# A change to a kernel

A Trainium2 kernel in raw Bass. Each change is traced through the code before it is run; then its result is given, and at the end why.

## The inputs

From the reference program:

~~~python
D_MODEL = 1024
BATCH = 1
SEQ = 2048
DEPTH = 1
DEC_BATCH = 8
DEC_SEQ = 1
PAST_LEN = 4096
PAGE_SIZE = 128
D_MIX = D_MODEL
D_ATT = D_MIX // 2
D_POOL = D_MIX - D_ATT
N_HEADS = 8
V_DIM = D_ATT // N_HEADS
NOPE_DIM = 64
ROPE_DIM = 32
QK_DIM = NOPE_DIM + ROPE_DIM
Q_LORA = 256
KV_LORA = 128
ROPE_BASE = 10000.0
POOL_WINDOWS = (2, 4, 8, 16)
N_POOL_GROUPS = len(POOL_WINDOWS)
POOL_GROUP = D_POOL // N_POOL_GROUPS
POOL_PREV = max(POOL_WINDOWS) - 1
Q_BLOCK = 128
EPS = 1e-6
SM_SCALE = QK_DIM ** -0.5
OFF_Q = 0
OFF_KV = OFF_Q + Q_LORA
OFF_KR = OFF_KV + KV_LORA
OFF_GA = OFF_KR + ROPE_DIM
OFF_U = OFF_GA + D_ATT
OFF_GP = OFF_U + D_POOL
D_IN = OFF_GP + D_POOL
kernel_name = "hymba_mla_pool_decode_step"
_drawn_inputs = setup_inputs
def setup_inputs(seed: int = 0) -> dict:
    key = jax.random.key(seed)
    ks = jax.random.split(key, 32)
    n_pages = PAST_LEN // PAGE_SIZE
    n_pool_pages = (DEC_BATCH * n_pages * 5) // 4
    f32 = jnp.float32
    nrm = lambda k, shp, s=1.0: jax.random.normal(k, shp, f32) * s
    perm = jax.random.permutation(ks[7], n_pool_pages)[: DEC_BATCH * n_pages]
    return {
        "x_prompt": nrm(ks[0], (BATCH, SEQ, D_MODEL)),
        "x_sample": nrm(ks[1], (DEC_BATCH, DEC_SEQ, D_MODEL)),
        "c_prompt": nrm(ks[2], (BATCH, D_MODEL)),
        "c_sample": nrm(ks[3], (DEC_BATCH, D_MODEL)),
        "cache_ckv": nrm(ks[4], (DEPTH, n_pool_pages, PAGE_SIZE, KV_LORA)),
        "cache_krope": nrm(ks[5], (DEPTH, n_pool_pages, PAGE_SIZE, ROPE_DIM)),
        "state_pool": nrm(ks[6], (DEPTH, DEC_BATCH, POOL_PREV, D_POOL)),
        "page_table": perm.reshape(DEC_BATCH, n_pages).astype(jnp.int32),
        "ada_w": nrm(ks[8], (DEPTH, D_MODEL, 3 * D_MODEL), D_MODEL ** -0.5),
        "ada_b": nrm(ks[9], (DEPTH, 3 * D_MODEL), 0.02),
        "norm_w": 1.0 + nrm(ks[10], (DEPTH, D_MODEL), 0.02),
        "w_in": nrm(ks[11], (DEPTH, D_MODEL, D_IN), D_MODEL ** -0.5),
        "q_norm_w": 1.0 + nrm(ks[12], (DEPTH, Q_LORA), 0.02),
        "w_uq": nrm(ks[13], (DEPTH, Q_LORA, N_HEADS, QK_DIM), Q_LORA ** -0.5),
        "kv_norm_w": 1.0 + nrm(ks[14], (DEPTH, KV_LORA), 0.02),
        "w_uk": nrm(ks[15], (DEPTH, KV_LORA, N_HEADS, NOPE_DIM), KV_LORA ** -0.5),
        "w_uv": nrm(ks[16], (DEPTH, KV_LORA, N_HEADS, V_DIM), KV_LORA ** -0.5),
        "w_pool": nrm(ks[17], (DEPTH, N_POOL_GROUPS, POOL_GROUP, POOL_GROUP), POOL_GROUP ** -0.5),
        "b_pool": nrm(ks[18], (DEPTH, N_POOL_GROUPS, POOL_GROUP), 0.01),
        "pool_scale": 1.0 + nrm(ks[19], (DEPTH, D_POOL), 0.05),
        "w_out": nrm(ks[20], (DEPTH, D_MIX, D_MODEL), D_MIX ** -0.5),
        "final_norm_w": 1.0 + nrm(ks[21], (D_MODEL,), 0.02),
    }
def setup_inputs(seed=0):
    import zlib
    import numpy as np
    out = dict(_drawn_inputs(seed))
    spreads = {}
    factors = {'cache_ckv': 7.106,
     'cache_krope': 8.0,
     'norm_w': 3.021,
     'q_norm_w': 8.0,
     'kv_norm_w': 8.075,
     'b_pool': 8.0,
     'pool_scale': 3.213,
     'final_norm_w': 7.661}
    for name, (base, spread) in spreads.items():
        noise = np.random.default_rng([zlib.crc32(name.encode()), seed]).standard_normal(out[name].shape)
        drawn = base * np.exp(spread * noise) if base else spread * noise
        out[name] = __import__('jax').numpy.asarray(drawn.astype(out[name].dtype))
    for name, factor in factors.items():
        out[name] = (out[name] * factor).astype(out[name].dtype)
    return out
~~~

## The kernel

This version passes the check below. Parts that the changes do not touch are left out, as marked.

~~~python
from contextlib import ExitStack
import numpy as np
import concourse.bass as bass
from concourse import mybir
F32 = mybir.dt.float32
F32R = mybir.dt.float32r
BF16 = mybir.dt.bfloat16
I32 = mybir.dt.int32
U32 = mybir.dt.uint32
ALU = mybir.AluOpType
ACT = mybir.ActivationFunctionType
AX = mybir.AxisListType
P = 128
D = 1024
KC = D // P
S = 2048
NB = S // P
DB = 8
NC = DB + 1
H = 8
NOPE, ROPE, VD = 64, 32, 64
QK = NOPE + ROPE
QL, KVL = 256, 128
# ... lines 24 to 28 left out
OFF_KV, OFF_KR, OFF_GA = QL, QL + KVL, QL + KVL + ROPE
DIN = OFF_GA + DATT + 2 * DPOOL
LA = OFF_GA
LB = DIN - OFF_GA
OFF_U, OFF_GP = DATT, DATT + DPOOL
EPS = 1e-6
# ... lines 35 to 42 left out
class Map:
    def __init__(self, nc, start):
        self.nc, self.at = nc, start
    def __call__(self, name, shape, dt):
        size = {F32: 4, F32R: 4, BF16: 2, I32: 4, U32: 4}[dt]
        n = int(np.prod(shape[1:])) * size
        t = self.nc.alloc_sbuf_tensor_at(name, list(shape), dt, offset=self.at)
        self.at += (n + 31) // 32 * 32
        assert self.at <= 229344, (name, self.at)
        return t
def exists(n, count):
    return not isinstance(n, int) or 0 <= n < count
def stage_semaphore(nc, sems, name):
    sems.append(nc.alloc_semaphore(name))
    return sems[-1]
def release(nc, sems):
    nc.clear_and_free_semaphores(sems)
    nc.all_engine_barrier()
def peeled(eng, count, body, tail=1):
    body(0)
    with eng.Fori(1, count - tail) as i:
        body(i)
    for i in range(count - tail, count):
        body(i)
# ... lines 67 to 70 left out
def build(nc, t, o):
    x_blocks = t["x_prompt"].rearrange("a (n p) d -> p (a n) d", p=P)
# ... lines 73 to 75 left out
    mod_d = nc.dram_tensor("mod_scratch", (NC, 3 * D), F32, kind="Internal").ap()
# ... lines 77 to 81 left out
    keep = Map(nc, BASE)
# ... lines 83 to 87 left out
    rstd = keep("rstd", [P, NB], F32)
    coef_a = keep("coef_a", [P, KC, NC], F32)
    coef_b = keep("coef_b", [P, KC, NC], F32)
    vec_t = keep("vec_t", [P, 16], F32)
    lat_t = keep("lat_t", [P, 3, S], F32)
    after_lat = keep.at
    hs = [keep("hs_hi", [P, KC, P], F32R), keep("hs_lo", [P, KC, P], F32R)]
# ... lines 95 to 101 stand in the diff
        def psum(name, shape):
# ... lines 103 to 120 stand in the diff
        junk_s = m("junk_s", [DB, D], F32)
        hs32 = m("hs32", [P, KC, DB], F32)
        ps_mod = psum("ps_mod", [P, 6, 512])
        ps_c = psum("ps_c", [P, 512])
# ... lines 125 to 139 stand in the diff
        def _(sp):
            sp.dma_start(ident[:], t["c_ident"]).then_inc(const_in, 16)
            sp.dma_start(c_sb[0:DB, :], t["c_sample"]).then_inc(c_in, 16)
            sp.dma_start(c_sb[DB:NC, :], t["c_prompt"]).then_inc(c_in, 16)
            for k in range(KC):
                if k >= NA:
                    sp.wait_ge(ada_used, k - NA + 1)
                sp.dma_start(ada[:, k % NA, :], ada_rows[:, k, :]).then_inc(ada_in[k % NA], 16)
                if k == 0:
                    sp.dma_start(vecs[0:8, :], t["norm_w"].rearrange("a (c p) -> (a c) p", p=P)).then_inc(small_in, 16)
                    sp.dma_start(vecs[8:12, :], t["b_pool"][0]).then_inc(small_in, 16)
                    sp.dma_start(vecs[12:16, :], t["pool_scale"].rearrange("a (c p) -> (a c) p", p=P)).then_inc(small_in, 16)
                    sp.dma_start(bias[:], t["ada_b"].rearrange("a n -> (a n)").partition_broadcast(NC)).then_inc(small_in, 16)
                    sp.dma_start(masks[:, 0, :], t["c_mask_q"]).then_inc(masks_in, 16)
# ... lines 154 to 184 stand in the diff
            for part in hs:
                last = pool.memset(part[:].bitcast(F32), 0.0)
            last.then_inc(hs_zero, 1)
            pool.wait_ge(const_in, 16)
            pool.tensor_copy(identb[:], ident[:])
            pool.wait_ge(masks_in, 32)
            pool.tensor_copy(mask_q[:], masks[:, 0, :])
            pool.tensor_copy(mask_k[:], masks[:, 1, :])
            pool.wait_ge(wa_hi_ready, 1)
# ... lines 194 to 209 stand in the diff
                dve.tensor_tensor(mod[:, g * 512:(g + 1) * 512], ps_mod[0:NC, g, :], bias[:, g * 512:(g + 1) * 512],
                                  ALU.add).then_inc(mod_ready, 1)
            dve.wait_ge(vec_ready, 1)
            dve.wait_ge(mod_turned, 1)
            turned = ps_c[:, 0:2 * KC * NC].rearrange("p (k c n) -> p k c n", k=2, c=KC)
            dve.tensor_copy(coef_b[:], turned[:, 0])
            dve.scalar_tensor_tensor(out=coef_a[:], in0=turned[:, 1], scalar=1.0,
                                     in1=vec_t[:, 0:KC].unsqueeze(2).broadcast_to([P, KC, NC]),
                                     op0=ALU.add, op1=ALU.mult).then_inc(coef_ready, 1)
            dve.wait_ge(coef_ready, 1)
            dve.wait_ge(xs_turned, 1)
            xs_t = ps_t[:, 64:64 + KC * DB].rearrange("p (c b) -> p c b", c=KC)
            dve.tensor_tensor(hs32[:], xs_t, coef_a[:, :, 0:DB], ALU.mult).then_inc(hs_done, 1)
            dve.wait_ge(hs_done, 1)
            dve.tensor_tensor(hs32[:], hs32[:], coef_b[:, :, 0:DB], ALU.add).then_inc(hs_done, 1)
            dve.wait_ge(hs_done, 2)
            dve.wait_ge(hs_zero, 1)
# ... lines 227 to 236 stand in the diff
            pe.wait_ge(c_in, 32)
            for k in range(KC):
                last = pe.transpose(ps_c[:, k * NC:(k + 1) * NC], c_sb[:, k * P:(k + 1) * P], ident[0:NC, 0:NC])
            last.then_inc(c_turned, 1)
# ... lines 241 to 243 left out
            for k in range(KC):
                pe.wait_ge(ada_in[k % NA], 16 * (k // NA + 1))
                for g in range(6):
                    last = pe.matmul(ps_mod[0:NC, g, :], c_act[:, k, :], ada[:, k % NA, g * 512:(g + 1) * 512],
                                     start=(k == 0), stop=(k == KC - 1))
                last.then_inc(mod_summed if k == KC - 1 else ada_used, 1)
            pe.wait_ge(xs_scaled, 1)
            pe.wait_ge(vec_ready, 1)
            for k in range(KC):
                last = pe.transpose(ps_t[:, 64 + k * DB:64 + (k + 1) * DB], xs[:, k * P:(k + 1) * P], ident[0:DB, 0:DB])
            last.then_inc(xs_turned, 1)
            pe.wait_ge(mod_ready, 4)
# ... lines 256 to 263 stand in the diff
        ctx.callback(release, nc, sems)
        def psum(name, shape):
# ... lines 266 to 278 stand in the diff
        kn_w = m("kn_w", [P, KVL], F32)
        cosk = m("cosk", [P, NB, ROPE], F32)
        sink = m("sink", [P, NB, ROPE], F32)
        zs = m("zs_a", [DB, LA], F32)
        ps_x = psum("ps_x", [P, 2, 2, 512])
# ... lines 284 to 293 stand in the diff
        lat_out = [sem("lat_out0"), sem("lat_out1")]
        wb_hi, wb_lo = sem("wb_hi_ready"), sem("wb_lo_ready")
        zs_done, zs_ready, zs_out = sem("zs_done"), sem("zs_ready"), sem("zs_out")
        NP2 = NB // 2
# ... lines 298 to 305 stand in the diff
            sp.dma_start(sink[:], t["c_rope_rows"][1]).then_inc(tab_in, 16)
            def body(i):
                for b in range(2):
                    n = 2 * i + b
                    if exists(n + 2, NB):
                        sp.wait_ge(x_turned, n + 1)
                        sp.dma_start(xt[:, b, :], x_blocks[:, ds(n + 2, 1), :]).then_inc(x_in[b], 16)
# ... lines 313 to 324 stand in the diff
                    act.wait_ge(z_done, n - 1)
                act.activation(hb[0][:, b, :], h32[:, b, :], ACT.Copy).then_inc(h_hi, 1)
            def keep_lat(n, b):
                act.wait_ge(lat_turned, n + 1)
                act.activation(lat_t[:, :, ds(n * P, P)], ps_l[:, 0:3 * P].rearrange("p (c s) -> p c s", c=3),
                               ACT.Copy).then_inc(lat_kept, 1)
                act.dma_start(ckv_out[:, ds(n, 1), :], lat[:, b, OFF_KV:OFF_KR].unsqueeze(1)).then_inc(lat_out[b], 16)
                act.dma_start(kr_out[:, ds(n, 1), :], lat[:, b, OFF_KR:LA].unsqueeze(1)).then_inc(lat_out[b], 16)
# ... lines 333 to 342 stand in the diff
                    act.activation(junk[:, b, 0:QL], ps_z[:, b, 0:QL], ACT.Square, accum_out=stat[:, b, 0:1])
                    act.activation(junk[:, b, OFF_KV:OFF_KR], ps_z[:, b, OFF_KV:OFF_KR], ACT.Square,
                                   accum_out=stat[:, b, 1:2]).then_inc(ss_ready, 1)
                    if exists(n - 1, NB):
                        keep_lat(n - 1, 1 - b)
                    act.wait_ge(var_ready, n + 1)
# ... lines 349 to 359 stand in the diff
                act.wait_ge(lat_out[b], 16 * NB)
        @block.gpsimd
        def _(pool):
            def h_low(n, b):
                pool.wait_ge(h_hi, n + 1)
                pool.tensor_tensor(hb[1][:, b, :], h32[:, b, :], hb[0][:, b, :].bitcast(F32), ALU.subtract).then_inc(h_lo, 1)
            def body(i):
# ... lines 367 to 369 left out
                pool.wait_ge(wb_hi, i + 1)
                pool.tensor_tensor(wb[1][:, ds(i, 1), :], wraw[:].unsqueeze(1), wb[0][:, ds(i, 1), :].bitcast(F32),
                                   ALU.subtract).then_inc(wb_lo, 1)
                if exists(i + 1, KC):
                    pool.wait_ge(wb_lo, i + 1)
                    load_weights(i + 1)
            def load_weights(i):
                pool.dma_start(wraw[:].unsqueeze(1), w_in[:, ds(i, 1), LA:DIN]).then_inc(wb_in, 16)
            load_weights(0)
            h_low(0, 0)
            h_low(1, 1)
            peeled(pool, NP2, body)
        @block.vector
        def _(dve):
            def h_values(n, b):
                dve.wait_ge(x_turned, n + 1)
                if exists(n - 2, NB):
                    dve.wait_ge(h_lo, n - 1)
                for c in range(KC):
                    last = dve.tensor_scalar(h32[:, b, c * P:(c + 1) * P], ps_x[:, b, c // 4, (c % 4) * P:(c % 4 + 1) * P],
                                             coef_a[:, c, DB:NC], coef_b[:, c, DB:NC], ALU.mult, ALU.add)
                last.then_inc(h_ready, 1)
# ... lines 392 to 399 stand in the diff
                    if exists(n - 2, NB):
                        dve.wait_ge(lat_turned, n - 1)
                        dve.wait_ge(lat_out[b], 32 * i if b == 0 else 32 * i)
                    z = ps_z[:, b, :]
                    dve.tensor_tensor(lat[:, b, OFF_KR:LA], z[:, OFF_KR:LA], cosk[:, ds(n, 1), :].squeeze(1), ALU.mult)
                    dve.tensor_tensor(rot[:, b, 0:16], z[:, OFF_KR + 16:LA], sink[:, ds(n, 1), 0:16].squeeze(1), ALU.mult)
                    dve.tensor_tensor(rot[:, b, 16:32], z[:, OFF_KR:OFF_KR + 16], sink[:, ds(n, 1), 16:32].squeeze(1),
                                      ALU.mult).then_inc(step_done, 1)
                    dve.wait_ge(step_done, 2 * n + 1)
                    dve.tensor_tensor(lat[:, b, OFF_KR:LA], lat[:, b, OFF_KR:LA], rot[:, b, :], ALU.add)
                    dve.wait_ge(sd_ready, n + 1)
                    dve.reciprocal(stat[:, b, :], stat[:, b, :]).then_inc(step_done, 1)
                    dve.wait_ge(step_done, 2 * n + 2)
                    dve.scalar_tensor_tensor(out=lat[:, b, 0:QL], in0=z[:, 0:QL], scalar=stat[:, b, 0:1], in1=qn_w[:],
                                             op0=ALU.mult, op1=ALU.mult)
                    dve.scalar_tensor_tensor(out=lat[:, b, OFF_KV:OFF_KR], in0=z[:, OFF_KV:OFF_KR], scalar=stat[:, b, 1:2],
                                             in1=kn_w[:], op0=ALU.mult, op1=ALU.mult).then_inc(lat_ready, 1)
# ... lines 417 to 423 stand in the diff
        def _(pe):
            def turn_x(n, b):
                pe.wait_ge(x_scaled, n + 1)
                if exists(n - 2, NB):
                    pe.wait_ge(h_ready, n - 1)
                for c in range(KC):
                    last = pe.transpose(ps_x[:, b, c // 4, (c % 4) * P:(c % 4 + 1) * P], xt[:, b, c * P:(c + 1) * P], ident[:])
                last.then_inc(x_turned, 1)
# ... lines 432 to 438 left out
            def body(i):
                for b in range(2):
# ... lines 441 to 443 left out
                    pe.wait_ge(h_lo, n + 1)
                    if exists(n - 2, NB):
                        pe.wait_ge(lat_ready, n - 1)
                    for c in range(KC):
                        cols = slice(c * P, (c + 1) * P)
                        last = mm3(pe, ps_z[:, b, 0:LA], [hb[0][:, b, cols], hb[1][:, b, cols]],
# ... lines 450 to 455 left out
            peeled(pe, NP2, body)
            turn_lat(NB - 1, 1)
            for c in range(KC):
                last = mm3(pe, ps_s[:, 0:LA], [hs[0][:, c, :], hs[1][:, c, :]],
# ... lines 460 to 463 left out
    with ExitStack() as ctx:
        sems = []
        ctx.callback(release, nc, sems)
        def psum(name, shape):
            return ctx.enter_context(nc.psum_tensor("mix_" + name, shape, F32))
        def sem(name):
            return stage_semaphore(nc, sems, "mix_" + name)
        m = Map(nc, after_hs)
        u_ext = m("u_ext", [P, NG, PREV + T], F32)
        win = m("win", [P, 2, 2, PREV + T], F32)
        pooled = m("pooled", [P, NG, T], F32)
# ... lines 475 to 482 stand in the diff
        w_pool = m("w_pool", [P, NG, P], F32)
        count = m("count", [P, NG, 16], F32)
        early = m("early", [P, 16], F32)
        prev = m("prev", [PREV, DPOOL], F32)
        zs_b = xt[0:DB].rearrange("p b d -> p (b d)")[:, 0:LB]
# ... lines 488 to 492 left out
        x_in = [sem("x_in0"), sem("x_in1")]
        tab_in = sem("tab_in")
        x_scaled, x_turned, h_ready, h_hi, h_lo = (
            sem("x_scaled"), sem("x_turned"), sem("h_ready"), sem("h_hi"), sem("h_lo"))
# ... lines 497 to 507 left out
        block = ctx.enter_context(nc.Block())
        @block.sync
        def _(sp):
            for b in range(2):
                sp.dma_start(xt[:, b, :], x_blocks[:, b, :]).then_inc(x_in[b], 16)
# ... lines 513 to 515 left out
            def load_x(n, b):
                sp.wait_ge(x_turned, n - 1)
                sp.dma_start(xt[:, b, :], x_blocks[:, ds(n, 1), :]).then_inc(x_in[b], 16)
            def body(s, e):
# ... lines 520 to 522 left out
                for b in range(2):
                    sp.wait_ge(a_kept, 2 * s + b + 1)
                    sp.dma_start(gate_att_blocks[:, ds(2 * s + b, 1), :], gate_a[:, b, :].unsqueeze(1)).then_inc(a_out[b], 16)
                for g in range(NG):
                    sp.wait_ge(mixed_ready, 4 * s + g + 1)
                    sp.dma_start(pool_d[g][:, ds(s * T, T)], mixed[:, g, :]).then_inc(mixed_out[g], 16)
            for b in range(2):
                load_x(2 + b, b)
            peeled(sp, HALF, lambda i: [body(2 * i + e, e) for e in range(2)])
            sp.wait_ge(zs_ready, 3)
            sp.dma_start(zs_d[:, LA:DIN], zs_b).then_inc(zs_out, 16)
# ... lines 534 to 541 left out
        def _(act):
            def scale_x(n, b):
                act.wait_ge(x_in[b], 8 * (n - b) + 16)
                act.activation(xt[:, b, :], xt[:, b, :], ACT.Copy, scale=rstd[:, ds(n, 1)]).then_inc(x_scaled, 1)
            def h_high(s, e, b):
                act.wait_ge(h_ready, 2 * s + b + 1)
                if exists(s - 2, NS):
                    act.wait_ge(a_done, 2 * (s - 1))
                act.activation(hb[0][:, e, :, b * P:(b + 1) * P], h32[:].rearrange("p (c s) -> p c s", c=KC),
                               ACT.Copy).then_inc(h_hi, 1)
            def keep_u(s, g):
                act.wait_ge(u_done, 4 * s + g + 1)
                act.wait_ge(halo_ready, 4 * s + g + 1)
                act.activation(u_ext[:, g, PREV:], ps_u[:, g % 2, 0:T], ACT.Copy)
# ... lines 556 to 558 left out
            def body(s, e):
# ... lines 560 to 564 left out
                for b in range(2):
                    if exists(s + 2, NS):
                        scale_x(2 * s + 4 + b, b)
# ... lines 568 to 572 left out
            for b in range(2):
                scale_x(b, b)
            for b in range(2):
                h_high(0, 0, b)
            for b in range(2):
                scale_x(2 + b, b)
            peeled(act, HALF, lambda i: [body(2 * i + e, e) for e in range(2)])
        @block.gpsimd
        def _(pool):
            steps = [0]
            def h_low(s, e, b):
                pool.wait_ge(h_hi, 2 * s + b + 1)
                pool.tensor_tensor(hb[1][:, e, :, b * P:(b + 1) * P], h32[:].rearrange("p (c s) -> p c s", c=KC),
                                   hb[0][:, e, :, b * P:(b + 1) * P].bitcast(F32), ALU.subtract).then_inc(h_lo, 1)
            def window(s, g, done):
# ... lines 588 to 593 left out
                for level in range(g + 1):
# ... lines 595 to 599 left out
                    last = pool.tensor_tensor(dst, src[:, PREV + T - width:PREV + T],
                                              src[:, PREV + T - width - shift:PREV + T - shift], ALU.add)
# ... lines 602 to 614 left out
            peeled(pool, HALF, lambda i: [body(2 * i + e, e) for e in range(2)])
        @block.vector
        def _(dve):
            def h_values(n):
                dve.wait_ge(x_turned, n + 1)
                if exists(n - 1, NB):
                    dve.wait_ge(h_lo, n)
                for c in range(KC):
                    last = dve.tensor_scalar(h32[:, c * P:(c + 1) * P], ps_x[:, c // 4, (c % 4) * P:(c % 4 + 1) * P],
                                             coef_a[:, c, DB:NC], coef_b[:, c, DB:NC], ALU.mult, ALU.add)
                last.then_inc(h_ready, 1)
            def pooled_values(s, g, done):
# ... lines 627 to 630 left out
                first = isinstance(s, int) and s == 0
# ... lines 632 to 643 left out
            def mix(s, g):
# ... lines 645 to 647 left out
                dve.tensor_scalar(mixed[:, g, :], ps_y[:, g % 2, 0:T], vec_t[:, 8 + g:9 + g], vec_t[:, 12 + g:13 + g],
                                  ALU.add, ALU.mult).then_inc(y_step, 1)
# ... lines 650 to 664 left out
            peeled(dve, HALF, lambda i: [body(2 * i + e, e) for e in range(2)])
# ... lines 666 to 671 left out
        def _(pe):
            def turn_x(n, b):
                pe.wait_ge(x_scaled, n + 1)
                if exists(n - 1, NB):
                    pe.wait_ge(h_ready, n)
                for c in range(KC):
                    last = pe.transpose(ps_x[:, c // 4, (c % 4) * P:(c % 4 + 1) * P], xt[:, b, c * P:(c + 1) * P], ident[:])
                last.then_inc(x_turned, 1)
            def group(s, e, g):
# ... lines 681 to 684 left out
                for off, at in ((OFF_U, 0), (OFF_GP, T)):
                    cols = slice(off + g * P, off + (g + 1) * P)
                    for c in range(KC):
                        last = mm3(pe, ps_u[:, g % 2, at:at + T], [wb[0][:, c, cols], wb[1][:, c, cols]],
                                   [hb[0][:, e, c, :], hb[1][:, e, c, :]], c == 0, c == KC - 1)
                last.then_inc(u_done, 1)
            def body(s, e):
                pe.wait_ge(h_lo, 2 * s + 2)
# ... lines 693 to 697 left out
                for b in range(2):
                    if exists(s - 1, NS):
                        pe.wait_ge(a_kept, 2 * (s - 1) + b + 1)
                    for c in range(KC):
                        cols = slice(b * P, (b + 1) * P)
                        last = mm3(pe, ps_a[:, b, :], [hb[0][:, e, c, cols], hb[1][:, e, c, cols]],
                                   [wb[0][:, c, 0:DATT], wb[1][:, c, 0:DATT]], c == 0, c == KC - 1)
# ... lines 705 to 714 left out
            peeled(pe, HALF, lambda i: [body(2 * i + e, e) for e in range(2)])
# ... lines 716 to 734 left out
        I, j = tiles[k]
# ... lines 736 to 772 left out
    with ExitStack() as ctx:
        sems = []
        ctx.callback(release, nc, sems)
        def psum(name, shape):
            return ctx.enter_context(nc.psum_tensor("att_" + name, shape, F32))
        def sem(name):
            return stage_semaphore(nc, sems, "att_" + name)
# ... lines 780 to 830 left out
        def _(sp):
# ... lines 832 to 837 left out
            def store(h, I):
                sp.wait_ge(att_ready, NGRP * h + I + 1)
                sp.dma_start(att_groups[:, I, :, ds(h, 1), :].squeeze(2), att[:, I % 2]).then_inc(att_out[I % 2], 16)
# ... lines 841 to 856 left out
        def _(act):
            def prepare(g, slot, c):
                cols = slice(c * 512, (c + 1) * 512)
                act.wait_ge(k_done, NGRP * g + c + 1)
                act.activation(kk[slot][0][0:NOPE, cols], ps_k[0:NOPE, :], ACT.Copy).then_inc(k_hi_ready, 1)
                act.wait_ge(q32_ready, NGRP * g + c + 1)
                act.activation(q[slot][0][0:QK, cols], q32[0:QK, c % 2, :], ACT.Copy).then_inc(q_hi_ready, 1)
            def keep_max(g, slot, I):
                act.wait_ge(m_turned, NGRP * g + I + 1)
                act.activation(q[slot][0][QK:QK + 1, I * 512:(I + 1) * 512], ps_k[0:1, :], ACT.Copy).then_inc(m_kept, 1)
            def weights_high(g):
# ... lines 868 to 871 left out
                act.activation(wk[0][:, 0:NOPE], wk_raw[:], ACT.Copy).then_inc(wq_hi_ready, 1)
            def exponentials(h, k):
# ... lines 874 to 880 left out
                act.activation(ph[0][:, k % 4, 0:n], ps_s[:, k % 2, 0:n], ACT.Exp, scale=SCALE).then_inc(exp_done, 1)
            def values_high(g, slot):
                if exists(g - 2, H):
                    act.wait_ge(pv_done, NT * (g - 1))
                act.activation(vh[slot][0][:, 0:NB * VW].rearrange("p (n c) -> p n c", c=VW), v[:, :, ds(g, 1), :].squeeze(2),
                               ACT.Copy).then_inc(vh_hi_ready, 1)
            def keep_out(h, I):
# ... lines 888 to 890 left out
                act.activation(ot[0:VW, :], ps_o[0:VW, I % 2, :], ACT.Copy).then_inc(ot_ready, 1)
# ... lines 892 to 910 left out
            for c in range(NGRP):
                act.activation(lat_hi[:, :, c * 512:(c + 1) * 512], lat_t[:, :, c * 512:(c + 1) * 512],
                               ACT.Copy).then_inc(lat_hi_ready, 1)
                if c == 0:
                    act.wait_ge(wv_in, 16)
                    act.activation(wv[0][:], wv_raw[:], ACT.Copy).then_inc(wv_hi_ready, 1)
            act.wait_ge(filled, 1)
            for c in range(NGRP):
                cols = slice(c * 512, (c + 1) * 512)
                act.wait_ge(kr_turned, c + 1)
                act.activation(kr_cols[NOPE:QK, cols], (ps_s if c < 2 else ps_p)[0:ROPE, c % 2, :], ACT.Copy).then_inc(kr_copied, 1)
# ... lines 922 to 927 left out
            for what, n in first:
                if what == "values":
                    act.wait_ge(v_done, n + 1)
                    act.activation(v[:, n, :, 0:VD], ps_o[:, n % 2, :].rearrange("p (h d) -> p h d", h=H),
                                   ACT.Copy).then_inc(v_kept, 1)
# ... lines 933 to 939 left out
        def _(pool):
# ... lines 941 to 955 left out
            def values_low(g, slot):
                pool.wait_ge(vh_hi_ready, g + 1)
                hi, lo = (part[:, 0:NB * VW].rearrange("p (n c) -> p n c", c=VW) for part in vh[slot])
                pool.tensor_tensor(lo, v[:, :, ds(g, 1), :].squeeze(2), hi.bitcast(F32), ALU.subtract).then_inc(vh_ready, 1)
# ... lines 960 to 996 left out
        def _(dve):
            def prepare(g, slot, c):
# ... lines 999 to 1007 left out
                dve.tensor_tensor(q32[NOPE:QK, c % 2, :], q32[NOPE:QK, c % 2, :], rot[NOPE:QK, :], ALU.add).then_inc(q32_ready, 1)
# ... lines 1009 to 1029 left out
            def finish(h, I):
                dve.wait_ge(ot_turned, NGRP * h + I + 1)
                sums = ps_o[:, I % 2, 0:GRP * VW].rearrange("p (r c) -> p r c", r=GRP)
                dve.reciprocal(rec[:, I % 2, :].unsqueeze(2), sums[:, :, VD:VW]).then_inc(rec_ready, 1)
# ... lines 1034 to 1218 left out
    with ExitStack() as ctx:
        sems = []
        ctx.callback(release, nc, sems)
        def psum(name, shape):
            return ctx.enter_context(nc.psum_tensor("smp_" + name, shape, F32))
        def sem(name):
            return stage_semaphore(nc, sems, "smp_" + name)
# ... lines 1226 to 1230 left out
        junk = ms2("s_junk", [DB, OFF_KR], F32)
# ... lines 1232 to 1263 left out
        page_step, page_ready, ss_ready, var_ready, sd_ready, rot_step, lat_ready, kr_ready, silu_ready = (
            sem("page_step"), sem("page_ready"), sem("ss_ready"), sem("var_ready"), sem("sd_ready"), sem("rot_step"),
# ... lines 1266 to 1275 left out
        def _(sp):
# ... lines 1277 to 1294 left out
            sp.dma_start(o[5].rearrange("a b s k -> (a b s) k"), lat[:, OFF_KV:OFF_KR]).then_inc(out_done, 16)
            sp.dma_start(o[6].rearrange("a b s k -> (a b s) k"), lat[:, OFF_KR:LA]).then_inc(out_done, 16)
# ... lines 1297 to 1312 left out
        def _(act):
# ... lines 1314 to 1325 left out
            act.activation(junk[:, OFF_KV:OFF_KR], z[:, OFF_KV:OFF_KR], ACT.Square, accum_out=stat[:, 1:2]).then_inc(ss_ready, 1)
            act.wait_ge(var_ready, 1)
            act.activation(stat[:], stat[:], ACT.Sqrt).then_inc(sd_ready, 1)
            act.activation(z[:, LA:LA + DATT], z[:, LA:LA + DATT], ACT.Silu)
            act.activation(z[:, LA + OFF_GP:DIN], z[:, LA + OFF_GP:DIN], ACT.Silu).then_inc(silu_ready, 1)
            for n in range(KC):
                act.wait_ge(wo_in[n % NW], 16 * (n // NW + 1))
                act.activation(wo[0][:, n, :], wo_raw[:, n % NW, :], ACT.Copy).then_inc(wo_hi_ready, 1)
# ... lines 1334 to 1337 left out
        def _(dve):
# ... lines 1339 to 1352 left out
            dve.tensor_scalar(page_x[:], ps_o[:, DB:2 * DB], quarter[:], None, ALU.add).then_inc(page_ready, 1)
            dve.wait_ge(ss_ready, 1)
            dve.tensor_scalar(stat[:, 0:1], stat[:, 0:1], 1.0 / QL, EPS, ALU.mult, ALU.add)
            dve.tensor_scalar(stat[:, 1:2], stat[:, 1:2], 1.0 / KVL, EPS, ALU.mult, ALU.add).then_inc(var_ready, 1)
# ... lines 1357 to 1359 left out
            dve.tensor_tensor(rot[:, 0, 16:32], z[:, OFF_KR:OFF_KR + 16], tab[:, 1, 16:32], ALU.mult).then_inc(rot_step, 1)
            dve.wait_ge(rot_step, 1)
            dve.tensor_tensor(lat[:, OFF_KR:LA], lat[:, OFF_KR:LA], rot[:, 0, :], ALU.add).then_inc(rot_step, 1)
            dve.wait_ge(sd_ready, 1)
            dve.reciprocal(stat[:], stat[:]).then_inc(kr_ready, 1)
# ... lines 1365 to 1382 left out
            dve.tensor_tensor(wsum[:], wsum[:], u, ALU.add).then_inc(pool_dve, 1)
# ... lines 1384 to 1415 left out
            dve.tensor_tensor(mixed[:, DATT:], ps_a[0:DB, :], rows[:, 0, :], ALU.add).then_inc(pool_dve, 1)
# ... lines 1417 to 1423 left out
            dve.tensor_tensor(mixed[:, DATT:], mixed[:, DATT:], z[:, LA + OFF_GP:DIN], ALU.mult).then_inc(pool_dve, 1)
# ... lines 1425 to 1430 left out
        def _(pe):
# ... lines 1432 to 1438 left out
            pe.transpose(ps_m[0:ROPE, 3 * DB:4 * DB], lat[:, OFF_KR:LA], ident[0:DB, 0:DB]).then_inc(setup_pe, 1)
# ... lines 1440 to 1490 left out
        at = dict(zip(names, range(stride * NI + 2, UNITS)))
# ... lines 1492 to 1494 left out
    with ExitStack() as ctx:
        sems = []
        ctx.callback(release, nc, sems)
        def psum(name, shape):
            return ctx.enter_context(nc.psum_tensor("out_" + name, shape, F32))
        def sem(name):
            return stage_semaphore(nc, sems, "out_" + name)
# ... lines 1502 to 1525 left out
        junk = m("out_junk", [P, 2, D], BF16)
# ... lines 1527 to 1535 left out
        x_in = [sem("x_in0"), sem("x_in1")]
        gated, turned, hi_ready, lo_att, lo_pool = sem("gated"), sem("turned"), sem("hi_ready"), sem("lo_att"), sem("lo_pool")
        half_done, y_sum, ss_ready, var_ready, sd_ready, r_ready, y_ready = (
            sem("half_done"), sem("y_sum"), sem("ss_ready"), sem("var_ready"), sem("sd_ready"), sem("r_ready"), sem("y_ready"))
# ... lines 1540 to 1551 left out
        def _(sp):
            def load(n, b):
                sp.dma_start(ar[b][:].unsqueeze(1), att_blocks[:, ds(n, 1), :]).then_inc(r_in[b], 16)
                sp.dma_start(ga[b][:].unsqueeze(1), gate_att_blocks[:, ds(n, 1), :]).then_inc(r_in[b], 16)
                sp.dma_start(pc[b][:], pool_cols[:, :, ds(n * P, P)]).then_inc(r_in[b], 16)
            def load_x(n, b):
                sp.dma_start(xr[b][:].unsqueeze(1), x_blocks[:, ds(n, 1), :]).then_inc(x_in[b], 16)
# ... lines 1559 to 1569 left out
            sp.dma_start(gate[:], mod_d[DB, 2 * D:].partition_broadcast(P)).then_inc(tab_in, 16)
# ... lines 1571 to 1573 left out
            sp.dma_start(gs[:], mod_d[0:DB, 2 * D:]).then_inc(gs_in, 16)
            peeled(sp, DB, body)
            sp.wait_ge(y_sum, 3 * NB - 3)
            sp.dma_start(xr[0][0:DB, :], t["x_sample"].rearrange("b s d -> (b s) d")).then_inc(x_in[0], 16)
# ... lines 1578 to 1582 left out
        def _(act):
            def high(n, b):
# ... lines 1585 to 1588 left out
                act.activation(mh[b][:, GRP:, :], pc[b][:], ACT.Copy).then_inc(hi_ready, 1)
            def squares(n, b, rows):
                act.wait_ge(y_sum, 3 * n + 3)
                act.activation(junk[0:rows, b, :], y[b][0:rows, :], ACT.Square, accum_out=stat[0:rows, b:b + 1]).then_inc(ss_ready, 1)
            def root(n, b, rows):
                act.wait_ge(var_ready, n + 1)
                act.activation(stat[0:rows, b:b + 1], stat[0:rows, b:b + 1], ACT.Sqrt).then_inc(sd_ready, 1)
            def store(n, b):
                act.wait_ge(y_ready, n + 1)
                act.dma_start(y_blocks[:, ds(n, 1), :], y[b][:].unsqueeze(1)).then_inc(y_out[b], 16)
            def keep(s, j):
# ... lines 1600 to 1602 left out
                act.activation(crt[:] if ITEMS[j][0] == "r" else ckt[:, 0, :], ps_c[:, 0, :], ACT.Copy).then_inc(piece_kept[0], 1)
            def body(i, e):
                stride, at = sample_units(i)
                for u in range(UNITS):
# ... lines 1607 to 1619 left out
                    if u == at["exp"]:
# ... lines 1621 to 1623 left out
                        act.activation(pr[e][0:1, TPP, :], pr[e][0:1, TPP, :], ACT.Exp, scale=SCALE).then_inc(exp_ready, 1)
# ... lines 1625 to 1632 left out
        def _(pool):
# ... lines 1634 to 1636 left out
            def low(n, b):
                pool.wait_ge(hi_ready, n + 1)
                pool.tensor_tensor(ml[b][:, GRP:, :], pc[b][:], mh[b][:, GRP:, :].bitcast(F32), ALU.subtract).then_inc(lo_pool, 1)
# ... lines 1640 to 1654 left out
        def _(dve):
            def low(n, b):
                dve.wait_ge(hi_ready, n + 1)
                dve.tensor_tensor(ml[b][:, 0:GRP, :], ps_t[:].rearrange("p (c s) -> p c s", c=GRP),
                                  mh[b][:, 0:GRP, :].bitcast(F32), ALU.subtract).then_inc(lo_att, 1)
# ... lines 1660 to 1665 left out
            def add_x(n, b, rows):
                dve.wait_ge(x_in[b], 8 * (n - b) + 16)
                dve.wait_ge(y_sum, 3 * n + 2)
                dve.tensor_tensor(y[b][0:rows, :], y[b][0:rows, :], xr[b][0:rows, :], ALU.add).then_inc(y_sum, 1)
            def variance(n, b, rows):
                dve.wait_ge(ss_ready, n + 1)
                dve.tensor_scalar(stat[0:rows, b:b + 1], stat[0:rows, b:b + 1], 1.0 / D, EPS, ALU.mult, ALU.add).then_inc(var_ready, 1)
            def normalise(n, b, rows):
                dve.wait_ge(sd_ready, n + 1)
                dve.reciprocal(stat[0:rows, b:b + 1], stat[0:rows, b:b + 1]).then_inc(r_ready, 1)
# ... lines 1676 to 1687 left out
            def head_maxima(s, e):
# ... lines 1689 to 1691 left out
                dve.tensor_tensor(negm[:, e:e + 1], negm[:, e:e + 1], new_col[:, ds(s, 1)], ALU.max).then_inc(negm_ready, 1)
                dve.wait_ge(negm_ready, 2 * s + 2)
                dve.tensor_scalar(diag[:, e, :], ident[0:H, 0:H], negm[:, e:e + 1], -1.0, ALU.mult, ALU.mult).then_inc(diag_ready, 1)
            def shift(s, e):
# ... lines 1696 to 1702 left out
                dve.tensor_tensor(pr[e][0:1, TPP:TPP + 1, :], new_row[:, ds(s, 1), :], negb[0:1, e, :].unsqueeze(1),
                                  ALU.add).then_inc(shifted, 1)
            def denominators(s, e):
                dve.wait_ge(exp_ready, s + 1)
                dve.tensor_reduce(dsum[:, e, :], pr[e][:, 0:TPP, :].rearrange("p t h -> p h t"), AX.X, ALU.add).then_inc(dsum_ready, 1)
            def divide(s, e):
                dve.wait_ge(pv_done, s + 1)
                dve.reciprocal(rec[:, e, :], ps_o[:, H:2 * H]).then_inc(rec_ready, 1)
# ... lines 1711 to 1713 left out
            def body(i, e):
                stride, at = sample_units(i)
                for u in range(UNITS):
# ... lines 1717 to 1744 left out
                    if u == at.get("mix"):
                        dve.wait_ge(fin_pe, 1)
                        dve.tensor_tensor(mixed[:, 0:DATT], ps_c[0:DB, 0, :], z[:, LA:LA + DATT], ALU.mult).then_inc(fin_dve, 1)
# ... lines 1748 to 1920 left out
~~~

## The check

Each version is built for the chip and then run in the instruction-level simulator with its race detector on. The run must end, and the outputs must be finite and agree with the reference within bounds. A version can fail by a data race, a semaphore race, a deadlock, NaN or inf, wrong values, a read of memory that it has not written, or a refusal by the build. The simulator fills memory that was never written with NaN and refuses most reads of bytes that still belong to an earlier tile. The race detector takes semaphore waits and drains, with what follows from them, as order. Queue order serves between TensorE's matmuls and transposes, except in the row-tile case below; on another engine it does not order a compute instruction's write after an earlier compute instruction's read, whatever the distance. It also counts as data races, when nothing orders them, two engines on one PSUM bank and 32-partition quadrant, reads included; two matmuls from different row tiles of one tiling mode into one bank and quadrant; and two Pool instructions in which different Q7 cores both read or both write the same 16 partitions, the cores being counted from each operand's start partition. A wait on an engine's compute instruction covers its earlier compute instructions. Most reads of SBUF or PSUM bytes last written under another tensor's name are refused, padding included.

## Change 1, to the kernel above

~~~diff
--- before.py
+++ after.py
@@ -95,7 +95,36 @@
     after_hs = keep.at
     m = Map(nc, after_hs)
     wa = [m("wa_hi", [P, KC, LA], F32R), m("wa_lo", [P, KC, LA], F32R)]
-    after_wa = m.at
+    wb_at = m.at
+    xt_at = Map(nc, wb_at + 2 * KC * LB * 4)
+    xt = xt_at("lat_x", [P, 2, D], F32)
+    x_stat = xt_at("x_stat", [P, 2], F32)
+    x_junk = xt_at("x_junk", [P, D], BF16)
+    after_xt = xt_at.at
+    both_sems = []
+    x_in = [stage_semaphore(nc, both_sems, "x_in0"), stage_semaphore(nc, both_sems, "x_in1")]
+    x_squared, x_var_ready, x_sd_ready, rstd_ready, x_scaled, mod_out = (
+        stage_semaphore(nc, both_sems, name)
+        for name in ("x_squared", "x_var_ready", "x_sd_ready", "rstd_ready", "x_scaled", "mod_out"))
+    def square_x(act, n, b):
+        act.wait_ge(x_in[b], 16 * (n // 2 + 1) if isinstance(n, int) else 8 * (n - b) + 16)
+        if exists(n - 2, NB):
+            act.wait_ge(rstd_ready, n - 1)
+        if exists(n - 1, NB):
+            act.wait_ge(x_squared, n)
+        act.activation(x_junk[:], xt[:, b, :], ACT.Square, accum_out=x_stat[:, b:b + 1]).then_inc(x_squared, 1)
+    def x_variance(dve, n, b):
+        dve.wait_ge(x_squared, n + 1)
+        dve.tensor_scalar(x_stat[:, b:b + 1], x_stat[:, b:b + 1], 1.0 / D, EPS, ALU.mult, ALU.add).then_inc(x_var_ready, 1)
+    def x_rms(act, n, b):
+        act.wait_ge(x_var_ready, n + 1)
+        act.activation(x_stat[:, b:b + 1], x_stat[:, b:b + 1], ACT.Sqrt).then_inc(x_sd_ready, 1)
+    def x_rstd(dve, n, b):
+        dve.wait_ge(x_sd_ready, n + 1)
+        dve.reciprocal(rstd[:, bass.ds(n, 1)], x_stat[:, b:b + 1]).then_inc(rstd_ready, 1)
+    def scale_x(act, n, b):
+        act.wait_ge(rstd_ready, n + 1)
+        act.activation(xt[:, b, :], xt[:, b, :], ACT.Copy, scale=rstd[:, bass.ds(n, 1)]).then_inc(x_scaled, 1)
     with ExitStack() as ctx:
         sems = []
         ctx.callback(release, nc, sems)
@@ -103,18 +132,18 @@
             return ctx.enter_context(nc.psum_tensor("mod_" + name, shape, F32))
         def sem(name):
             return stage_semaphore(nc, sems, "mod_" + name)
-        NX = 3
-        xt = m("mod_x", [P, NX, D], F32)
+        m = Map(nc, wb_at)
+        low, m = m, Map(nc, after_xt)
         xs = m("mod_xs", [DB, D], F32)
-        wa_raw = m("wa_raw", [P, KC, LA], F32)
+        wa_raw = low("wa_raw", [P, KC, LA], F32)
         c_sb = m("c_sb", [NC, D], F32)
         c_act = m("c_act", [P, KC, NC], F32)
         vecs = m("vecs", [16, P], F32)
         bias = m("ada_b_rows", [NC, 3 * D], F32)
         mod = m("mod_rows", [NC, 3 * D], F32)
         NA = 5
-        ada = m("ada", [P, NA, 3 * D], F32)
-        ss = m("x_ss", [P, NB], F32)
+        ada = low("ada", [P, NA, 3 * D], F32)
+        assert low.at <= xt_at.at - 4 * D
         ss_s = m("xs_ss", [DB, 1], F32)
         rstd_s = m("xs_rstd", [DB, 1], F32)
         masks = m("masks_f32", [P, 2, P], F32)
@@ -125,15 +154,13 @@
         ps_t = psum("ps_t", [P, 512])
         const_in, masks_in, c_in, small_in, xs_in = sem("const_in"), sem("masks_in"), sem("c_in"), sem("small_in"), sem("xs_in")
         ada_in = [sem(f"ada_in{k}") for k in range(NA)]
-        x_in = [sem(f"x_in{k}") for k in range(NX)]
         wa_in = sem("wa_in")
         c_turned, c_ready, vec_turned, vec_ready = sem("c_turned"), sem("c_ready"), sem("vec_turned"), sem("vec_ready")
         ada_used, mod_summed, mod_ready, mod_turned = sem("ada_used"), sem("mod_summed"), sem("mod_ready"), sem("mod_turned")
-        x_squared, xs_squared, ss_zero, var_ready, sd_ready, rstd_ready = (
-            sem("x_squared"), sem("xs_squared"), sem("ss_zero"), sem("var_ready"), sem("sd_ready"), sem("rstd_ready"))
+        xs_squared, var_ready, sd_ready, xs_rstd_ready = sem("xs_squared"), sem("var_ready"), sem("sd_ready"), sem("xs_rstd_ready")
         wa_hi_ready, wa_lo_ready = sem("wa_hi_ready"), sem("wa_lo_ready")
-        hs_zero, xs_scaled, xs_turned, hs_done, coef_ready, mod_out = (
-            sem("hs_zero"), sem("xs_scaled"), sem("xs_turned"), sem("hs_done"), sem("coef_ready"), sem("mod_out"))
+        hs_zero, xs_scaled, xs_turned, hs_done, coef_ready = (
+            sem("hs_zero"), sem("xs_scaled"), sem("xs_turned"), sem("hs_done"), sem("coef_ready"))
         ada_rows = t["ada_w"].rearrange("a (c p) n -> p (a c) n", p=P)
         block = ctx.enter_context(nc.Block())
         @block.sync
@@ -154,31 +181,26 @@
                     sp.dma_start(masks[:, 1, :], t["c_mask_k"]).then_inc(masks_in, 16)
             sp.wait_ge(mod_ready, 6)
             sp.dma_start(mod_d, mod[:]).then_inc(mod_out, 16)
-            sp.wait_ge(mod_out, 16)
         @block.scalar
         def _(act):
             act.dma_start(xs[:], t["x_sample"].rearrange("b s d -> (b s) d")).then_inc(xs_in, 16)
             act.dma_start(wa_raw[:], w_in[:, :, 0:LA]).then_inc(wa_in, 16)
-            for n in range(NX):
+            for n in range(2):
                 act.dma_start(xt[:, n, :], x_blocks[:, n, :]).then_inc(x_in[n], 16)
             act.wait_ge(c_turned, 1)
             act.activation(c_act[:].rearrange("p c n -> p (c n)"), ps_c[:, 0:KC * NC], ACT.Silu).then_inc(c_ready, 1)
-            act.wait_ge(ss_zero, 1)
             act.wait_ge(xs_in, 16)
             act.activation(junk_s[:], xs[:], ACT.Square, accum_out=ss_s[:]).then_inc(xs_squared, 1)
             act.wait_ge(var_ready, 1)
             act.activation(ss_s[:], ss_s[:], ACT.Sqrt).then_inc(sd_ready, 1)
             act.wait_ge(wa_in, 16)
             act.activation(wa[0][:], wa_raw[:], ACT.Copy).then_inc(wa_hi_ready, 1)
-            for n in range(NB):
-                act.wait_ge(x_in[n % NX], 16 * (n // NX + 1))
-                act.activation(xt[:, n % NX, :], xt[:, n % NX, :], ACT.Square,
-                               accum_out=ss[:, n:n + 1]).then_inc(x_squared, 1)
-                if n >= 1 and n - 1 + NX < NB:
-                    act.wait_ge(x_squared, n)
-                    act.dma_start(xt[:, (n - 1) % NX, :], x_blocks[:, n - 1 + NX, :]).then_inc(x_in[(n - 1) % NX], 16)
-            act.wait_ge(var_ready, 2)
-            act.activation(ss[:], ss[:], ACT.Sqrt).then_inc(sd_ready, 1)
+            for n in range(2):
+                square_x(act, n, n)
+            for n in range(2):
+                x_rms(act, n, n)
+            for n in range(2):
+                scale_x(act, n, n)
         @block.gpsimd
         def _(pool):
             pool.memset(ones[:], 1.0)
@@ -194,16 +216,18 @@
             pool.tensor_tensor(wa[1][:], wa_raw[:], wa[0][:].bitcast(F32), ALU.subtract).then_inc(wa_lo_ready, 1)
         @block.vector
         def _(dve):
-            dve.memset(ss[:], 0.0)
-            dve.memset(ss_s[:], 0.0).then_inc(ss_zero, 1)
             dve.wait_ge(vec_turned, 1)
             dve.tensor_copy(vec_t[:], ps_t[:, 0:16]).then_inc(vec_ready, 1)
             dve.wait_ge(xs_squared, 1)
             dve.tensor_scalar(ss_s[:], ss_s[:], 1.0 / D, EPS, ALU.mult, ALU.add).then_inc(var_ready, 1)
             dve.wait_ge(sd_ready, 1)
-            dve.reciprocal(rstd_s[:], ss_s[:]).then_inc(rstd_ready, 1)
-            dve.wait_ge(rstd_ready, 1)
+            dve.reciprocal(rstd_s[:], ss_s[:]).then_inc(xs_rstd_ready, 1)
+            dve.wait_ge(xs_rstd_ready, 1)
             dve.tensor_scalar(xs[:], xs[:], rstd_s[:], None, ALU.mult).then_inc(xs_scaled, 1)
+            for n in range(2):
+                x_variance(dve, n, n)
+            for n in range(2):
+                x_rstd(dve, n, n)
             dve.wait_ge(small_in, 64)
             dve.wait_ge(mod_summed, 1)
             for g in range(6):
@@ -227,10 +251,6 @@
             dve.tensor_copy(hs[0][:, :, 0:DB], hs32[:]).then_inc(hs_done, 1)
             dve.wait_ge(hs_done, 3)
             dve.tensor_tensor(hs[1][:, :, 0:DB], hs32[:], hs[0][:, :, 0:DB].bitcast(F32), ALU.subtract).then_inc(hs_done, 1)
-            dve.wait_ge(x_squared, NB)
-            dve.tensor_scalar(ss[:], ss[:], 1.0 / D, EPS, ALU.mult, ALU.add).then_inc(var_ready, 1)
-            dve.wait_ge(sd_ready, 2)
-            dve.reciprocal(rstd[:], ss[:]).then_inc(rstd_ready, 1)
         @block.tensor
         def _(pe):
             pe.wait_ge(const_in, 16)
@@ -256,8 +276,8 @@
             for k in range(2 * KC):
                 last = pe.transpose(ps_c[:, k * NC:(k + 1) * NC], mod[:, k * P:(k + 1) * P], ident[0:NC, 0:NC])
             last.then_inc(mod_turned, 1)
-    wb_at = Map(nc, after_wa)
-    wb = [wb_at("wb_hi", [P, KC, LB], F32R), wb_at("wb_lo", [P, KC, LB], F32R)]
+    wb_map = Map(nc, wb_at)
+    wb = [wb_map("wb_hi", [P, KC, LB], F32R), wb_map("wb_lo", [P, KC, LB], F32R)]
     ds = bass.ds
     with ExitStack() as ctx:
         sems = []
@@ -266,13 +286,13 @@
             return ctx.enter_context(nc.psum_tensor("lat_" + name, shape, F32))
         def sem(name):
             return stage_semaphore(nc, sems, "lat_" + name)
-        m = Map(nc, wb_at.at)
-        xt = m("lat_x", [P, 2, D], F32)
+        ctx.callback(release, nc, both_sems)
+        m = Map(nc, after_xt)
         h32 = m("lat_h32", [P, 2, D], F32)
         hb = [m("lat_h_hi", [P, 2, D], F32R), m("lat_h_lo", [P, 2, D], F32R)]
         wraw = m("lat_wraw", [P, LB], F32)
         lat = m("lat_rows", [P, 2, LA], F32)
-        junk = m("lat_junk", [P, 2, OFF_KR], BF16)
+        junk = x_junk[:, 0:2 * OFF_KR].rearrange("p (b k) -> p b k", b=2)
         stat = m("lat_stat", [P, 2, 2], F32)
         rot = m("lat_rot", [P, 2, ROPE], F32)
         qn_w = m("qn_w", [P, QL], F32)
@@ -284,10 +304,9 @@
         ps_z = psum("ps_z", [P, 2, 512])
         ps_l = psum("ps_l", [P, 512])
         ps_s = psum("ps_s", [P, 512])
-        x_in = [sem("x_in0"), sem("x_in1")]
         tab_in, wb_in = sem("tab_in"), sem("wb_in")
-        x_scaled, x_turned, h_ready, h_hi, h_lo = (
-            sem("x_scaled"), sem("x_turned"), sem("h_ready"), sem("h_hi"), sem("h_lo"))
+        x_turned, h_ready, h_hi, h_lo = (
+            sem("x_turned"), sem("h_ready"), sem("h_hi"), sem("h_lo"))
         z_done, ss_ready, var_ready, sd_ready, step_done = (
             sem("z_done"), sem("ss_ready"), sem("var_ready"), sem("sd_ready"), sem("step_done"))
         lat_ready, lat_turned, lat_kept = sem("lat_ready"), sem("lat_turned"), sem("lat_kept")
@@ -298,8 +317,6 @@
         block = ctx.enter_context(nc.Block())
         @block.sync
         def _(sp):
-            for b in range(2):
-                sp.dma_start(xt[:, b, :], x_blocks[:, b, :]).then_inc(x_in[b], 16)
             sp.dma_start(qn_w[:], t["q_norm_w"].rearrange("a n -> (a n)").partition_broadcast(P)).then_inc(tab_in, 16)
             sp.dma_start(kn_w[:], t["kv_norm_w"].rearrange("a n -> (a n)").partition_broadcast(P)).then_inc(tab_in, 16)
             sp.dma_start(cosk[:], t["c_rope_rows"][0]).then_inc(tab_in, 16)
@@ -313,12 +330,10 @@
             peeled(sp, NP2, body)
             sp.wait_ge(zs_ready, 1)
             sp.dma_start(zs_d[:, 0:LA], zs[:]).then_inc(zs_out, 16)
+            sp.wait_ge(mod_out, 16)
             sp.wait_ge(zs_out, 16)
         @block.scalar
         def _(act):
-            def scale_x(n, b):
-                act.wait_ge(x_in[b], 16 * (n // 2 + 1) if isinstance(n, int) else 8 * (n - b) + 16)
-                act.activation(xt[:, b, :], xt[:, b, :], ACT.Copy, scale=rstd[:, ds(n, 1)]).then_inc(x_scaled, 1)
             def h_high(n, b):
                 act.wait_ge(h_ready, n + 1)
                 if exists(n - 2, NB):
@@ -333,10 +348,15 @@
             def body(i):
                 for b in range(2):
                     n = 2 * i + b
+                    if exists(n - 1, NB) and exists(n + 3, NB):
+                        act.wait_ge(ss_ready, n)
                     if exists(n + 3, NB):
-                        scale_x(n + 3, 1 - b)
+                        square_x(act, n + 3, 1 - b)
                     if exists(n + 2, NB):
                         h_high(n + 2, b)
+                    if exists(n + 3, NB):
+                        x_rms(act, n + 3, 1 - b)
+                        scale_x(act, n + 3, 1 - b)
                     act.wait_ge(z_done, n + 1)
                     if exists(n - 2, NB):
                         act.wait_ge(var_ready, n - 1)
@@ -349,11 +369,11 @@
                     act.activation(stat[:, b, :], stat[:, b, :], ACT.Sqrt).then_inc(sd_ready, 1)
                 act.wait_ge(wb_in, 16 * i + 16)
                 act.activation(wb[0][:, ds(i, 1), :], wraw[:].unsqueeze(1), ACT.Copy).then_inc(wb_hi, 1)
-            scale_x(0, 0)
-            scale_x(1, 1)
             h_high(0, 0)
             h_high(1, 1)
-            scale_x(2, 0)
+            square_x(act, 2, 0)
+            x_rms(act, 2, 0)
+            scale_x(act, 2, 0)
             peeled(act, NP2, body, tail=2)
             keep_lat(NB - 1, 1)
             for b in range(2):
@@ -392,8 +412,12 @@
             def body(i):
                 for b in range(2):
                     n = 2 * i + b
+                    if exists(n + 3, NB):
+                        x_variance(dve, n + 3, 1 - b)
                     if exists(n + 2, NB):
                         h_values(n + 2, b)
+                    if exists(n + 3, NB):
+                        x_rstd(dve, n + 3, 1 - b)
                     dve.wait_ge(ss_ready, n + 1)
                     dve.tensor_scalar(stat[:, b, 0:1], stat[:, b, 0:1], 1.0 / QL, EPS, ALU.mult, ALU.add)
                     dve.tensor_scalar(stat[:, b, 1:2], stat[:, b, 1:2], 1.0 / KVL, EPS, ALU.mult, ALU.add).then_inc(var_ready, 1)
@@ -417,7 +441,9 @@
             dve.wait_ge(tab_in, 64)
             h_values(0, 0)
             h_values(1, 1)
-            peeled(dve, NP2, body)
+            x_variance(dve, 2, 0)
+            x_rstd(dve, 2, 0)
+            peeled(dve, NP2, body, tail=2)
             dve.wait_ge(zs_done, 1)
             dve.tensor_copy(zs[:], ps_s[0:DB, 0:LA]).then_inc(zs_ready, 1)
         @block.tensor
@@ -475,8 +501,8 @@
         gate_p = m("gate_p", [P, NG, T], F32)
         mixed = m("mixed", [P, NG, T], F32)
         gate_a = m("gate_a", [P, 2, DATT], F32)
-        assert m.at <= after_wa
-        m = Map(nc, wb_at.at)
+        assert m.at <= wb_at
+        m = Map(nc, wb_map.at)
         hb = [m("mix_h_hi", [P, 2, KC, T], F32R), m("mix_h_lo", [P, 2, KC, T], F32R)]
         xt = m("mix_x", [P, 2, D], F32)
         h32 = m("mix_h32", [P, D], F32)
~~~

### Trace

1. The hunks, in order.
- SBUF: `xt` ("lat_x", [P,2,D]), `x_stat` and `x_junk` sit above `wb` and span the mod and lat stages. `both_sems` holds `x_in`, `x_squared`, `x_var_ready`, `x_sd_ready`, `rstd_ready`, `x_scaled`, `mod_out`. Five helpers are new.
- Mod map: `wa_raw` and `ada` move to `low` at `wb_at`, the rest to `after_xt`; `ss` goes; a new assert.
- Mod semaphores: `ss_zero` goes, `xs_rstd_ready` is new.
- Mod SP drops `wait_ge(mod_out, 16)`; mod ACT handles blocks 0 and 1 only.
- Mod DVE drops both memsets, gains `x_variance` and `x_rstd` for 0 and 1, and drops the `ss` tail.
- `wb_map` is a rename.
- Lat stage: releases `both_sems`; `junk` becomes a view of `x_junk`; local `x_in` and `x_scaled` go.
- Lat SP drops two loads and waits on `mod_out`.
- Lat ACT and DVE gain the chain for n+3 and a prologue for block 2; DVE gets `tail=2`.
- Mix stage: renamed offsets.

2. Space. LA = 416, LB = 1536. `wb` takes 2·8·1536·4 = 98304 bytes. `low` holds 13312 + 5·12288 = 74752. `xt_at.at` is `wb_at` + 98304 + 8192 + 32 + 2048 = `wb_at` + 108576, so the bound is `wb_at` + 104480 and the assert holds; `low` also ends below `xt`. The lat map grows by 32 + 2048 − 1536 = 544 bytes. BASE and the first `keep` tensors are left out, so no total can be formed. Mod tensors above `after_xt` take about 39 KiB, less than the lat tensors there (h32, hb, wraw, cosk, sink and lat alone exceed 38 KB, with `zs`, `qn_w` and others on top), so the two are of similar size.

3. The removed memsets. Does `accum_out=ss_s[:]` or `x_stat` need zeros first? `lat_stat` and the out stage's `stat` take `accum_out` with no printed memset, and a lat slot is written again after holding a reciprocal, which is right only if the output overwrites. The Trainium skill, VectorE: DVE Perf Modes, describes an accumulator output as a separate read of the accumulator into its destination; for ScalarE the skill does not say. The reuse of `lat_stat` supports overwriting. The removed `act.wait_ge(ss_zero, 1)` guarded only those memsets.

4. Mod stage, deadlock. ACT: `square_x` 0 waits `x_in[0]` ≥ 16; `square_x` 1 waits `x_in[1]` ≥ 16 and `x_squared` ≥ 1, which orders the two `x_junk` writes. DVE's `x_variance` waits `x_squared` 1 and 2, ACT's `x_rms` waits `x_var_ready` 1 and 2, `x_rstd` waits `x_sd_ready` 1 and 2, `scale_x` waits `rstd_ready` 1 and 2. DVE reaches this after `sd_ready` ≥ 1, which ACT gives earlier. PE needs `c_ready` and `xs_scaled`, both given before the new code. No cycle forms. At stage end `x_in` is 16 each and the five chain semaphores are 2.

5. `mod_out`. The DMA reads `mod` ("mod_rows") in SBUF, and the wait on it moves to the end of lat SP. `mod_out` is now outside `sems`. Offsets from `after_xt` in the mod stage: `xs` 0–4096, `c_sb` 4096–8192, `c_act` 288 bytes to 8480, `vecs` 512 to 8992, `bias` 12288 to 21280, `mod` 21280–33568, on partitions 0–8. In the lat stage: `h32` 0–8192, `lat_h_hi` 8192–16384, `lat_h_lo` 16384–24576, `wraw` 24576–30720, `lat` 30720–34048. So `lat_h_lo`, `wraw` and `lat_rows` overlap `mod`.

6. What orders that DMA's read before these writes? Lat Pool begins with `load_weights(0)`, `pool.dma_start(wraw[:]...)`, with no wait at all; it writes bytes 24576–30720 on all partitions, inside `mod`. `h_low(1, 1)` writes `hb[1][:, 1, :]` at 20480–24576, also overlapping, after only `h_hi` ≥ 2. The sole wait on `mod_out` is `sp.wait_ge(mod_out, 16)` after `zs_ready`, at the end of the stage. Between lie the block's end, `clear_and_free_semaphores` and `all_engine_barrier()`. SP issued the DMA before the barrier, but the Trainium skill, DMA: Bandwidth & Descriptors, states that the completion semaphore is the ordering a kernel has, and that nothing orders DMAs across the 16 engines. An engine barrier says that SP has issued, not that the transfer has read its source. Whether the barrier also drains DMA queues is not printed, and the Trainium skill does not say; every printed stage ends with explicit waits (`zs_out`, `lat_out`, formerly `mod_out`). On the printed lines the read of `mod` and the write of `wraw` are unordered.

7. `xt` loads. SP loads n+2 into slot b after `x_turned` ≥ n+1; the transpose waited `x_scaled` ≥ n+1, which covers the square's read. `x_in[0]` for block 2: 16·2 = 32, one load from mod ACT plus one. Block 7, slot 1: 8·6+16 = 64, four loads. Block 15: 16·8 = 128. The counts agree.

8. Lat prologue. ACT: `h_high` 0 and 1, then `square_x(2)` waits `x_in[0]` 32, `rstd_ready` 1, `x_squared` 2. DVE: `h_values` 0 and 1, `x_variance(2)` at `x_squared` 3, `x_rstd(2)` at `x_sd_ready` 3. This closes, provided PE turns blocks 0 and 1 first; those lines are left out.

9. Lat loop. At n=0 ACT squares block 3, which needs `x_turned` ≥ 2; DVE takes variance 3, then `h_values(2)` needing `x_turned` 3 from `x_scaled` 3, given in the prologue; ACT takes `h_high(2)` after `z_done`; root, reciprocal and scale of 3 follow in alternation. At n=7 the same holds with block 10. With `tail=2`, the loop runs i = 1..5 (n+3 ≤ 14); n=12 handles block 15 and n=13 skips 16. `x_stat` slot reuse is closed by `wait_ge(rstd_ready, n - 1)`.

10. The shared `x_junk`. `junk` slot 0 is columns 0–384, slot 1 is 384–768; `square_x` writes 0–1024. Earlier latent squares before `square_x(n+3)`: `act.wait_ge(ss_ready, n)` covers those of n−1. `square_x` before the latent squares of the same n: `x_rms` waits `x_var_ready`, which follows `x_squared`. For n = 13 to 15 no `square_x` runs, and the slots alternate under `wait_ge(var_ready, n - 1)`. Both uses carry one tensor name and nothing reads them. The write-after-write is ordered both ways.

11. Names and release. `xt` is loaded under "lat_x" before any read; `rstd[:, n]` is written by `x_rstd` before `scale_x`, and all 16 columns exist for the mix stage. `both_sems` is released at lat exit after SP's `mod_out` wait, with a barrier, so the later read of `mod_d` is ordered.

12. Weighing. The new statistics chain closes in counts and order. The one open place is steps 5 and 6: the outgoing `mod` DMA against `load_weights(0)` into `wraw`, then `h_low(1, 1)`, with no wait between on any schedule. The forecast is a data race at the start of the lat stage; a barrier that drains DMAs would turn it into a pass.

Verdict before the run: it fails with a data race (chance of passing: 22 in 100).

### Result

The version failed with a data race.

~~~text
RaceCondition: Single-core race (core 0)
WRITE(lat_wraw_315) without proper synchronization with prior op READ(mod_rows_72) that updates mod_out to 16, but this WRITE only waited on mod_out >= 0. Both are SDMA packets (numbered per (queue, engine) ring, over the whole run, in the order their producers registered them): prior is packets on HWDGE queue of SP (qSPDynamicHW) engines 0,1,2,3,4,5,6,7,8 (#17 on engine 0); current is packets on SWDGE queue 0 (qPoolDynamic) engines 0,1,2,3,4,5,6,7,8,9,10,11,12,13,14,15 (#0 on engine 0): different DMA queues, and nothing but a waited semaphore orders packets across queues. Remedy: wait the ear [cut]
Prior Instruction I-103 :  SP DMACopy wait:S[mod_mod_ready]>=6 out=[dt.float32@mod_scratch_set:[[3072, 9], [1, 3072]]] in=[dt.float32@mod_rows_72_set:[[3072, 9], [1, 3072]]] queue=qSPDynamicHW mode=Copy oob_is_err=True cce_op=AluOpType.bypass single_packet=False ant_dge_precooked=True  update:S[mod_out]+=16
Current Instruction I-607 :  PL DMACopy out=[dt.float32@lat_wraw_315_set:[[1536, 128], [1, 1536]]] in=[dt.float32@in_w_in_dram_set+416:[[1952, 128], [1, 1536]]] queue=qPoolDynamic mode=Copy oob_is_err=True cce_op=AluOpType.bypass single_packet=False ant_dge_precooked=False  update:S[lat_wb_in]+=16
~~~

## Trying a fix

Step 6 found it. The prior op I-103 is the SP store of "mod_rows", adding 16 to mod_out; the current op I-607 is `load_weights(0)` into "lat_wraw", with mod_out >= 0. Waiting in Pool before that load also orders `h_low(1, 1)` and, through h_lo, DVE's `lat` writes.

~~~diff
--- before.py
+++ after.py
@@ -396,4 +396,5 @@
             def load_weights(i):
                 pool.dma_start(wraw[:].unsqueeze(1), w_in[:, ds(i, 1), LA:DIN]).then_inc(wb_in, 16)
+            pool.wait_ge(mod_out, 16)
             load_weights(0)
             h_low(0, 0)
~~~

All 16 increments mean that the store has read `mod`; the Pool load and both `h_low` calls follow them. PE's wait on h_lo and DVE's on ss_ready carry that order to `lat`. SP's tables lie above 34048, past `mod`'s end at 33568. The store needs nothing from the lat stage, so no cycle forms, and no space is added. The risk left is a second fault in the loops' left-out lines. Chance of passing: 85 in 100.

The patched version passed the check.

The pass confirms that Pool's wait closes the reported pair and that no second fault stood behind it in this check; the version was not run on a chip. The patch cures the fault. `h_low(0, 0)` at 16384–20480 does not touch `mod` and waits only by its place after the load. What it gives up is the overlap of the store with Pool's first load and `h_low` calls. SP's late `wait_ge(mod_out, 16)` is now redundant.

## Why change 1 failed

For a compute engine, or for a DMA on another ring, the source bytes of a store issued by SP, as here, are free only once a waited semaphore shows the store complete; the issuer's passing a barrier is not that. Only within one ring does a later packet's write come after an earlier packet's read without a wait, and here the store is on SP's queue and the load on Pool's. Before the change, SP's wait stood ahead of the `release` barrier.

A chip is exposed too: a late read would carry `w_in` values into columns 824–2359 of `mod_d`, and the out stage reads columns from 2048 (`mod_d[DB, 2 * D:]`) as its gate.

The trace in hindsight. Steps 5 and 6 decided it, and their offsets recount correctly. One number is off: in step 2 the mod tensors above `after_xt` sum to 39008 bytes (33568+32+32+1024+4096+256), about 38 KiB rather than 39 KiB. The result settles step 6's doubt: the detector does not take `all_engine_barrier()` as completion of the store.

Step 6's second overlap, `h_low(1, 1)` at 20480–24576, and the one of `lat_rows` in step 5 remain in the patched version, now ordered after Pool's wait.

Among the steps resting on left-out lines are step 4 (PE's `c_ready` wait), step 6 ("every printed stage ends with explicit waits", as later stage ends are not printed), step 8 (PE's first turns) and step 9 (PE's later turns and its `z_done` increment). Step 3 inferred that `accum_out` overwrites; the patched version keeps the memsets removed and passes, which supports this in the simulator and settles nothing about the chip.

To carry over. To carry over: when a wait on the completion semaphore of a store DMA issued by SP moves past a stage barrier, work out which next-stage tensors land on the DMA's SBUF source bytes, and check that each first writer, DMA loads included, is ordered after a waited semaphore that shows the store complete, unless its packets follow the store's on the same rings.
